# A change to a kernel

A Trainium2 kernel in raw Bass. Each change is traced through the code before it is run; then its result is given, and at the end why.

## The inputs

From the reference program:

~~~python
D_MODEL = 1024
BATCH = 1
SEQ = 256
DEPTH = 2
CHUNK = 64
N_EVEN = (DEPTH + 1) // 2
N_ODD = DEPTH // 2
EPS = 1e-6
NEG_INF = -1e30
HEAD_DIM = 64
A_HEADS = 8
A_KV_HEADS = 2
A_GROUP = A_HEADS // A_KV_HEADS
A_WINDOW = 128
A_WIN_CHUNKS = A_WINDOW // CHUNK
B_HEADS = 8
B_LEFT_CHUNKS = 8
B_MAX_REL = 256
A_Q_W = A_HEADS * HEAD_DIM
A_KV_W = A_KV_HEADS * HEAD_DIM
B_W = B_HEADS * HEAD_DIM
IN_W = A_Q_W + 2 * A_KV_W + 3 * B_W
IN_SPLITS = [A_Q_W, A_Q_W + A_KV_W, A_Q_W + 2 * A_KV_W, A_Q_W + 2 * A_KV_W + B_W, A_Q_W + 2 * A_KV_W + 2 * B_W]
MIX_W = A_Q_W + B_W
C_HEADS = 16
C_Q_LORA = 384
C_KV_LORA = 256
C_NOPE = 64
C_ROPE = 32
C_QK = C_NOPE + C_ROPE
C_V = 64
ROPE_THETA = 10000.0
Q_BLOCK = 128
D_FF = 2816
N_EXPERTS = 8
TOP_K = 2
EXPERT_FF = 3584
kernel_name = "hybrid_chunk_causal_swa_u2_mla_moe"
~~~

The reference program's inputs, by name, type and shape:

~~~text
x: float32 [1, 256, 1024]
ev_attn_norm: float32 [1, 1024]
ev_w_in: float32 [1, 1024, 2304]
ev_a_q_norm: float32 [1, 64]
ev_a_k_norm: float32 [1, 64]
ev_a_sinks: float32 [1, 8]
ev_b_q_norm: float32 [1, 64]
ev_b_k_norm: float32 [1, 64]
ev_b_rel_bias: float32 [1, 8, 513]
ev_w_out: float32 [1, 1024, 1024]
ev_ffn_norm: float32 [1, 1024]
ev_w_gate: float32 [1, 1024, 2816]
ev_w_up: float32 [1, 1024, 2816]
ev_w_down: float32 [1, 2816, 1024]
od_attn_norm: float32 [1, 1024]
od_w_dq: float32 [1, 1024, 384]
od_q_a_norm: float32 [1, 384]
od_w_uq: float32 [1, 384, 1536]
od_w_dkv: float32 [1, 1024, 288]
od_kv_a_norm: float32 [1, 256]
od_w_ukv: float32 [1, 256, 2048]
od_q_norm: float32 [1, 96]
od_k_norm: float32 [1, 96]
od_w_o: float32 [1, 1024, 1024]
od_ffn_norm: float32 [1, 1024]
od_router: float32 [1, 1024, 8]
od_e_gate: float32 [1, 8, 1024, 3584]
od_e_up: float32 [1, 8, 1024, 3584]
od_e_down: float32 [1, 8, 3584, 1024]
~~~

## The kernel

This version passes the check below. Parts that the changes do not touch are left out, as marked.

~~~python
from contextlib import ExitStack
import numpy as np
import concourse.bass as bass
from concourse import mybir
ALU = mybir.AluOpType
ACT = mybir.ActivationFunctionType
AX = mybir.AxisListType
F32 = mybir.dt.float32
F32R = mybir.dt.float32r
I32 = mybir.dt.int32
U32 = mybir.dt.uint32
P = 128
D = 1024
KD = D // P
# ... lines 15 to 20 left out
HD = 64
# ... lines 22 to 25 left out
C_QK = C_NOPE + C_ROPE
# ... lines 27 to 33 left out
PAIRS = N_EXP // 2
# ... lines 35 to 37 left out
RING = 7
PIECE = KD * NW
# ... lines 40 to 48 left out
E_RING = 8
E_PIECE = RING * PIECE // E_RING
E_KIND = 8
E_PIECES = 3 * E_KIND
E_UNITS = E_PIECE // NW
HALF_K = 14
# ... lines 55 to 64 left out
Q_GROUPS = ((0, 5), (5, 10), (10, 16))
# ... lines 66 to 78 left out
A_Q, A_K, A_V, B_Q, B_K, B_V = 0, 512, 640, 768, 1280, 1792
# ... lines 80 to 120 left out
def plan(w):
    pieces, quarters = [], []
    def add(stage, src, nk, n, place, kind="", c=0):
# ... lines 124 to 129 left out
    def cols(ap, c0, n):
        return ap[0, :, c0:c0 + n].rearrange("(k p) n -> p k n", p=P)
    for j, (c0, n) in enumerate(IN_COLS):
        add("in", cols(w["w_in"], c0, n), KD, n, j)
    for j in range(2):
        add("out", w["w_out"][0, j * NW:(j + 1) * NW, :].rearrange("(k p) n -> p k n", p=P), 4, D, j, "rows", j)
    place = 3
    chunks = [(c0, min(NW, D_FF - c0)) for c0 in range(0, D_FF, NW)]
    down = lambda c: w["w_down"][0, chunks[c][0]:sum(chunks[c]), :].rearrange("(k p) n -> p k n", p=P)
    for c, (c0, n) in enumerate(chunks):
        for kind, name in (("gate", "w_gate"), ("up", "w_up")):
            add("ffn", cols(w[name], c0, n), KD, n, place % RING, kind, c)
            place += 1
        for d in [c - 1] * (c > 0) + [c] * (c == len(chunks) - 1):
            add("ffn", down(d), chunks[d][1] // P, D, place % RING, "down", d)
# ... lines 145 to 149 left out
    for j, (stage, src, nk, n) in enumerate(small):
# ... lines 151 to 189 left out
def trunk(nc, a, out):
# ... lines 191 to 196 left out
    EQ = E_PIECES * E_UNITS // 2
# ... lines 198 to 203 left out
    with ExitStack() as ctx:
        def sb(name, shape, dt=F32):
            return ctx.enter_context(nc.sbuf_tensor(name, shape, dt))
        def sem(name):
            return ctx.enter_context(nc.semaphore(name))
# ... lines 209 to 211 left out
        flat = sb("flat", [P, 2 * TB * D])
        xres = flat[:, 0:TB * D].rearrange("p (t d) -> p t d", t=TB)
        h = sb("h", [P, TB, D])
# ... lines 215 to 218 left out
        gs = flat[:, TB * D:TB * D + TB * NW].rearrange("p (t n) -> p t n", t=TB)
        act_t = sb("act_t", [P, TB, NW])
        y = flat[:, TB * D + TB * NW:]
# ... lines 222 to 246 left out
        gsf = flat[:, TB * D:TB * D + TB * NW]
# ... lines 248 to 262 left out
        def q_squares(t, j):
            c0, c1 = (g * C_QK for g in Q_GROUPS[j])
            if t == 0:
                return hf[:, c0:c1]
            return gsf[:, c0:c1] if j < 2 else y[:, 0:c1 - c0]
# ... lines 268 to 278 left out
        e_arrived = [sem(f"e_arrived{i}") for i in range(E_RING)]
# ... lines 280 to 398 left out
        def k_pair(u, t):
            c = A_K if u == 0 else B_K + (2 * u - A_HEADS) * HD
            return proj[:, t, c:c + 2 * HD]
        def v_of(n, t):
            g = ORDER0[n]
            c = A_V + g // (A_HEADS // A_KV) * HD if g < A_HEADS else B_V + (g - A_HEADS) * HD
            return proj[:, t, c:c + HD]
        def turns_k(u):
            return u == 0 or u >= A_HEADS // 2
        def gate_bank(c):
            return (4, 6)[c] if c < 2 else 2 * (c % 2)
        LAST_CHUNK = (D_FF - 1) // NW
        def turns_after(p, q):
            if q != p["q0"] + 1:
                return None
            return 0 if p["kind"] == "gate" and p["c"] == 1 else \
                LAST_CHUNK if p["kind"] == "down" and p["c"] == LAST_CHUNK - 1 else None
        def hidden_at(c):
            return (aT_hi, aT_lo) if c < LAST_CHUNK else (hT_hi, hT_lo)
        def o_psum(g):
            r = 64 * (g % 2)
            return bank[7][r:r + 64, 0:SEQ]
        def o_bank(j, t):
            return bank[4 - 4 * j + t]
        first_o = pieces[stage_pieces("o")[0]]["q0"]
        route = sb("route", [P, 16, TB * N_EXP])
        pos_t = sb("pos_t", [P, TB, SLOTS + 1])
        gate_t = sb("gate_t", [P, TB, SLOTS + 1])
        cnt = sb("cnt", [P, 8, N_EXP])
        ids_f = sb("ids_f", [P, SLOTS + 2])
        ids = sb("ids", [1, SLOTS + 2], I32)
        cur = sb("cur", [P, TB])
        pick_t = sb("pick_t", [P, TB, 3])
        idx_t = sb("idx_t", [P, 3], U32)
        idx_next, idx_cur, zero_u = (idx_t[:, i:i + 1] for i in range(3))
        gates = sb("gates", [P, 7])
        lower = gates[:, 6:7]
        next_pair, cur_pair = gates[:, 0:2], gates[:, 2:4]
        gate_cur, rinv_cur, seen_rows, seen_y = (gates[:, i:i + 1] for i in range(2, 6))
        oh = act_t
        e_hi_at = [w_hi[:, p, :].rearrange("p (a n) -> p a n", a=8) for p in range(SPLITS)]
        e_hi_at += [hT_hi[:, :, CAP:2 * CAP]]
        e_lo_at = [w_lo[:, p, :].rearrange("p (a n) -> p a n", a=8) for p in range(SPLITS)]
        e_lo_at += [hT_lo[:, :, CAP:2 * CAP]]
        eT_hi = aT_hi[:, :, :].rearrange("p a n -> p (a n)")
        eT_lo = aT_lo[:, :, :].rearrange("p a n -> p (a n)")
        he = h[:, 0, :]
        ye = h[:, 1, :]
        ye_act = flat[:, 0:E_FF]
        n_act = flat[:, 0:E_FF // 2]
        n_actT = flat[:, E_FF // 2:E_FF]
        n_rowsT = flat[:, E_FF:E_FF + NW].rearrange("p (a n) -> p a n", a=4)
        ring_flat = ring[:, :, :].rearrange("p a b -> p (a b)")
        key, rank, narrow_by = (cnt[:, i, :] for i in (4, 5, 6))
        higher = kr[:, :, :].rearrange("p t n -> p (t n)").rearrange("p (e f) -> p e f", e=N_EXP)
        chosen = kr[:, :, :].rearrange("p t n -> p (t n)").rearrange("p (a b e) -> p a b e", a=PAIRS, b=2)
        spread = ones[:, :].rearrange("p (t j e) -> p t j e", t=TB, j=N_EXP)
        h_rows = nc.dram_tensor("h_rows", (SEQ, D), F32, kind="Internal").ap()
        h_halves = h_rows.rearrange("s (b d) -> (s b) d", b=2)
        out_halves = out[0].rearrange("s (b d) -> (s b) d", b=2)
        router = y[:, 0:KD * N_EXP]
        logitsT = y[0:N_EXP, NW:NW + SEQ]
        logits_done = sem("logits_done")
        logits_copied = sem("logits_copied")
        spare_ready = sem("spare_ready")
        mask_ready = sem("mask_ready")
        counted = sem("counted")
        route_ready = sem("route_ready")
        gain_row_loaded = sem("gain_row_loaded")
        cur_ready = sem("cur_ready")
        slot_ready = sem("slot_ready")
        e_hi = sem("e_hi")
        e_lo = sem("e_lo")
        e_silu = sem("e_silu")
        e_hidden = sem("e_hidden")
        e_turned = sem("e_turned")
        e_aT_hi = sem("e_aT_hi")
        e_aT_lo = sem("e_aT_lo")
        e_once = sem("e_once")
        n_rows = sem("n_rows")
# ... lines 479 to 484 stand in the diff
        sorted_ready = sem("sorted_ready")
        h_stored = sem("h_stored")
        x_stored = sem("x_stored")
        placed = sem("placed")
        idx_ready = sem("idx_ready")
        idx_taken = sem("idx_taken")
        gate_taken = sem("gate_taken")
        gathered = sem("gathered")
        rows_turned = sem("rows_turned")
        y_ready = sem("y_ready")
        scattered = sem("scattered")
        FACTOR = {"in": (NORM, rinv_ready, 1), "dq": (NORM, rinv_ready, 3), "dkv": (NORM, rinv_ready, 3),
                  "uq": (2, lat_rinv, 1), "ukv": (64, lat_rinv, 2)}
        HEAD_SUMS0 = 5
        SPLIT_FIRST = {1: "ffn", 2: "dq"}
        ROW_ENDS = [pieces[stage_pieces(s)[-1]]["q1"] - 1 for s in ("out", "ffn")]
        X_ADDS = {0: 0, 1: 4, 2: 8, 3: 12}
        TURNS = 16 * E_PIECES // E_RING
        def e_ring(i):
            return ring_flat[:, i % E_RING * E_PIECE:(i % E_RING + 1) * E_PIECE]
        def e_quarter(n):
            at = E_ORDER[n] * QUARTER % (E_RING * E_PIECE)
            return ring_flat[:, at:at + QUARTER]
        def upto(s, each, more):
            loop, fixed = s
            return each * fixed + more if loop is None else loop * each + (each * fixed + more)
        def piece_arrived(i):
            return 16 * (i // E_RING + 1)
        def split_of_piece(i):
            return NQ + last_use(i) + 1
        block = ctx.enter_context(nc.Block())
        @block.sync
        def _(sp):
            def load_rows(which):
                if which == "bias":
                    for dst, keys in ((bias0, P), (bias1, 2 * P)):
                        src = bass.AP(a["ev_b_rel_bias"].tensor, MAX_REL + 1 - P,
                                      [[1, P], [2 * MAX_REL + 1, B_HEADS], [1, keys]])
                        sp.dma_start(dst, src).then_inc(braw_loaded, 16)
                else:
                    sp.dma_start(sinks[:, :], a["ev_a_sinks"].to_broadcast([P, A_HEADS])).then_inc(rows_loaded, 16)
                    sp.dma_start(gq[:, :], a["od_q_norm"].to_broadcast([P, C_QK])).then_inc(rows_loaded, 16)
                    sp.dma_start(gk[:, :], a["od_k_norm"].to_broadcast([P, C_QK])).then_inc(rows_loaded, 16)
            sp.dma_start(cst[:, 0:C_TRI], const[:, 0:C_TRI]).then_inc(consts_loaded, 16)
            for half in range(2):
                cols = slice(half * NW, (half + 1) * NW)
                sp.dma_start(xres[:, :, cols], x_in[0].rearrange("(t p) d -> p t d", p=P)[:, :, cols])\
                  .then_inc(x_loaded[half], 16)
                for j in (2 * half, 2 * half + 1):
                    sp.dma_start(ring[:, 0, j * QUARTER:(j + 1) * QUARTER].rearrange("p (k n) -> p k n", k=2),
                                 pieces[0]["src"][:, 2 * j:2 * j + 2, :]).then_inc(first_arrived[j], 16)
            for n, p in enumerate(pieces):
                if n == 0:
                    continue
                if n == 1:
                    for j in range(4):
                        sp.dma_start(ring[:, 1, j * QUARTER:(j + 1) * QUARTER].rearrange("p (k n) -> p k n", k=2),
                                     p["src"][:, 2 * j:2 * j + 2, :])\
                          .then_inc(second_arrived[j] if j < 3 else arrived[p["place"]], 16)
                    sp.dma_start(cst[:, C_TRI:], const[:, C_TRI:]).then_inc(tables_loaded, 16)
                    load_rows("bias")
                    continue
                if n == 3:
                    load_rows("gains")
                before = [m for m in range(n) if pieces[m]["place"] == p["place"]]
                if before:
                    sp.wait_ge(lo_ready, pieces[before[-1]]["q1"])
                if p["stage"] == "ffn" and p["place"] >= 5 and all(pieces[m]["stage"] != "ffn" for m in before):
                    sp.wait_ge(pv_done, HEADS0)
                if p["stage"] == "ffn" and p["place"] == 2:
# ... lines 555 to 568 stand in the diff
                    sp.wait_ge(lo_ready, max(p["q1"] for p in pieces if p["place"] in under))
                    if 5 in under or 6 in under:
                        sp.wait_ge(pv_done, HEADS)
                else:
                    sp.wait_ge(lo_ready, split_of_piece(i - E_RING))
                load(0, i)
# ... lines 575 to 588 stand in the diff
                    if i < E_RING:
                        sp.wait_ge(n_used, upto(s, E_PIECES, E_PIECES - E_RING + i + 1))
                    else:
                        sp.wait_ge(lo_ready, upto(s, EQ, EQ + split_of_piece(i - E_RING)))
                    load(e, i)
            sp.wait_ge(route_ready, 1)
            over = sp.value_load(ids[0:1, OVER_AT:OVER_AT + 1], min_val=0, max_val=OVER)
            sp.wait_ge(spare_ready, 1)
            last = over + (PAIRS - 1)
            for pair in range(PLAIN):
                load_narrow((None, pair))
                load_wide((None, pair))
# ... lines 601 to 607 stand in the diff
            return bank[b][:, half * SEQ:(half + 1) * SEQ]
        def late_bank(k):
            return bank[(2, 3, 0, 5)[k - KD // 2]]
        def experts_pe(pe, three, turn_norm):
            def idle_matmuls(n):
                for _ in range(n):
                    pe.matmul(bank[6][:, :], aT_hi[:, 1, 0:P], aT_hi[:, 1:3, :].rearrange("p a n -> p (a n)"),
                              start=True, stop=True)
            def logits(k):
                pe.wait_ge(hT_lo_ready, 3 * KD + k + 1)
                es = slice(k * N_EXP, (k + 1) * N_EXP)
                return three(bank[4][0:N_EXP, 0:SEQ], aT_hi[:, 0, es], aT_lo[:, 0, es], hT_hi[:, k, :], hT_lo[:, k, :],
                             k == 0, k == KD - 1)
            for k in range(KD // 2):
                logits(k)
            for t in range(TB):
                pe.wait_ge(x_added, X_ADDS[3] - TB + t + 1)
                for k in range(KD // 2, KD):
                    mm = pe.transpose(late_bank(k)[:, t * P:(t + 1) * P], xres[:, t, k * P:(k + 1) * P], ident)
                    if t == TB - 1:
                        mm.then_inc(hT_turned, 1)
            idle_matmuls(3)
            for k in range(KD // 2, KD):
                mm = logits(k)
            mm.then_inc(logits_done, 1)
            pe.wait_ge(logits_copied, 1)
            for t in range(TB):
                mm = pe.transpose(bank[4][:, SEQ + t * N_EXP:SEQ + (t + 1) * N_EXP],
                                  logitsT[:, t * P:(t + 1) * P], ident[0:N_EXP, 0:N_EXP])
            mm.then_inc(logits_done, 1)
            idle_matmuls(9)
            pe.wait_ge(mask_ready, 1)
            mask = lambda t: route[:, 0, t * N_EXP:(t + 1) * N_EXP]
            tri = cst[:, C_TRI:C_TRI + P]
            pe.matmul(bank[5][:, 0:8], tri, mask(0), start=True, stop=True)
            pe.matmul(bank[5][:, 8:16], ones[:, :], mask(0), start=True, stop=False)
            pe.matmul(bank[5][:, 8:16], tri, mask(1), start=False, stop=True)
            pe.matmul(bank[5][:, 16:24], ones[:, :], mask(0), start=True, stop=False)
            pe.matmul(bank[5][:, 16:24], ones[:, :], mask(1), start=False, stop=True).then_inc(counted, 1)
            idle_matmuls(6)
            def first_rows():
                pe.wait_ge(h_ready, 2)
                pe.wait_ge(first_hot, 1)
                for k in range(KD):
                    for t in range(TB):
                        mm = pe.matmul(bank[1 + k // 4 * 2][:, (k % 4) * P:(k % 4 + 1) * P],
                                       h[:, t, k * P:(k + 1) * P], oh[:, t, 0:CAP], start=(t == 0), stop=(t == 1))
                    if k % 4 == 3:
                        mm.then_inc(rows_turned, 1)
            def place():
                for t in range(TB):
                    mm = pe.matmul(bank[7][:, 0:3], oh[:, t, 0:CAP], pick_t[:, t, :], start=(t == 0), stop=(t == 1))
                mm.then_inc(placed, 1)
            def turn_rows():
                for k in range(KD):
                    mm = pe.transpose(bank[1 + k // 4 * 2][:, (k % 4) * P:(k % 4 + 1) * P],
                                      he[:, k * P:(k + 1) * P], ident)
                    if k % 4 == 3:
                        mm.then_inc(rows_turned, 1)
            def out(b):
                return bank[b][:, :].rearrange("p (a n) -> p a n", a=4)
            def quarter(s, n):
                pe.wait_ge(lo_ready, upto(s, EQ, NQ + n + 1))
                for m, u in enumerate(units_at(n)):
                    wh, wl = (at[place_of(n)][:, 4 * m:4 * m + 4, :] for at in (e_hi_at, e_lo_at))
                    kind, k, b = unit_of(u)
                    if kind == "down":
                        half = slice(k % 8 * P, (k % 8 + 1) * P)
                        mm = three(out(D_BANK[b]), eT_hi[:, half], eT_lo[:, half], wh, wl, k == 0, k == 2 * HALF_K - 1)
                    else:
                        mm = three(out((G_BANK if kind == "gate" else U_BANK)[b]), hT_hi[:, k, 0:CAP], hT_lo[:, k, 0:CAP],
                                   wh, wl, k == 0, b in ended_banks(kind, n))
                mm.then_inc(quarter_used, 1)
            def wide(s):
                def turn(g):
                    pe.wait_ge(e_hidden, upto(s, E_UNITS, 4 if g < 3 else E_UNITS))
                    for b in range(4):
                        half, r = divmod(4 * g + b, HALF_K)
                        at = half * HALF_K * P
                        mm = pe.transpose(bank[T_BANK[g % 2]][:, b * P:(b + 1) * P],
                                          ye_act[:, at + r:at + HALF_K * P:HALF_K], ident)
                    mm.then_inc(e_turned, 1)
                up0 = E_KIND * E_UNITS // 2
                down0 = 2 * up0
                for n in range(EQ):
                    if n in (0, 2):
                        pe.wait_ge(e_lo, upto(s, 2, n // 2 + 1))
                    if n == 3:
                        pe.wait_ge(gate_taken, upto(s, 2, 1))
                    if n == up0:
                        pe.wait_ge(idx_ready, upto(s, 2, 2))
                    if up0 <= n < up0 + 4:
                        pe.wait_ge(e_silu, upto(s, E_UNITS, min(2 * (n - up0) + 1, E_UNITS - 1)))
                    if n == down0 - 1:
                        pe.wait_ge(e_silu, upto(s, E_UNITS, E_UNITS))
                        turn(0)
                    if n >= down0 and (n - down0) % 4 == 0:
                        pe.wait_ge(e_aT_lo, upto(s, 7, (n - down0) // 4 + 1))
                    quarter(s, n)
                    if n >= down0 and (n - down0) % 4 == 1 and n + 4 < EQ:
                        turn((n - down0) // 4 + 1)
                    if n == 18:
                        pe.wait_ge(slot_ready, upto(s, 2, 2))
                        place()
                    if n == 72:
                        pe.wait_ge(gathered, upto(s, 32, 16))
# ... lines 714 to 720 stand in the diff
                    for b in range(tiles):
                        half, r = divmod(first + b, HALF_K // 2)
                        at = half * HALF_K * P // 2
                        mm = pe.transpose(bank[N_T_BANK[g % 2]][:, b * P:(b + 1) * P],
                                          n_act[:, at + r:at + HALF_K * P // 2:HALF_K // 2], ident)
                    mm.then_inc(n_turned, 1)
                def both(dst, n, left, rights, first, final):
                    for g in range(2):
                        mm = pe.matmul(dst[g * CAP_N:(g + 1) * CAP_N, 0:n], left, rights[g], start=first, stop=final)
                    return mm
                def here(i):
                    pe.wait_ge(e_arrived[i % E_RING], upto(s, 2 * TURNS, TURNS + piece_arrived(i)))
                pe.wait_ge(n_rows, upto(s, 1, 1))
                for i in range(2 * E_KIND):
                    up, k = divmod(i, E_KIND)
                    here(i)
                    if i == E_KIND:
                        pe.wait_ge(y_ready, upto(s, 2, 1))
                        pe.wait_ge(idx_ready, upto(s, 2, 3))
                    w = e_ring(i).rearrange("p (m g) -> p g m", g=2)
                    left = n_rowsT[:, k % 4, k // 4 * CAP_N:(k // 4 + 1) * CAP_N]
                    for b, (at, n) in enumerate(N_BLOCKS):
                        mm = both(bank[4 * up + b], n, left, [w[:, g, at:at + n] for g in range(2)], k == 0, k == KD - 1)
                        if k == KD - 1 and b < 3:
                            mm.then_inc(n_block, 1)
                    mm.then_inc(n_used, 1)
                    if i == 5:
                        pe.wait_ge(slot_ready, upto(s, 2, 3))
                        place()
                turn(0)
                pe.wait_ge(n_hidden, upto(s, 4, 3))
                for k in range(2 * HALF_K):
# ... lines 753 to 758 stand in the diff
                    at = k * D
                    mm = both(bank[N_D_BANK], NW, left, [ring_flat[:, at + g * NW:at + (g + 1) * NW] for g in range(2)],
                              k == 0, k == 2 * HALF_K - 1)
                    if any((E_UNITS * (j + 1) - 1) // 2 == k for j in range(E_KIND)):
                        mm.then_inc(n_used, 1)
                    if k % 8 == 2 and k + 8 < 2 * HALF_K + 4:
                        turn(k // 8 + 1)
                    if k == 20:
                        pe.wait_ge(gathered, upto(s, 32, 32))
                        turn_rows()
            first_rows()
            pe.wait_ge(slot_ready, 1)
            place()
            pe.wait_ge(route_ready, 1)
            over = pe.value_load(ids[0:1, OVER_AT:OVER_AT + 1], min_val=0, max_val=OVER)
            last = over + (PAIRS - 1)
            wide((None, 0))
            for pair in range(PLAIN):
                narrow((None, pair))
                wide((None, pair + 1))
# ... lines 779 to 785 stand in the diff
            def three(dst, hi, lo, whi, wlo, first, final):
                pe.matmul(dst, hi, whi, start=first, stop=False)
                pe.matmul(dst, lo, whi, start=False, stop=False)
                return pe.matmul(dst, hi, wlo, start=False, stop=final)
            def product(q, dst, s_hi, s_lo, ks=None):
                n, k0, kn = quarters[q]
                p = pieces[n]
                pe.wait_ge(lo_ready, q + 1)
                if n in normed:
                    pe.wait_ge(hT_lo_ready, KD * normed[n] + k0 + kn)
                for k in ks or range(k0, k0 + kn):
                    for o in range(0, p["n"], NW):
                        for t in range(TB):
                            m = min(NW, p["n"] - o)
                            at = (k - k0) * p["n"] + o
                            mm = three(dst(t, o // NW)[:, 0:m], s_hi(k, t), s_lo(k, t),
                                       w_hi[:, q % SPLITS, at:at + m], w_lo[:, q % SPLITS, at:at + m],
                                       *flags(p, k))
                        if q in ROW_ENDS and o == 0 and k + 1 == k0 + kn:
                            mm.then_inc(first_half, 1)
                if ks is None or k0 + kn - 1 in ks:
                    mm.then_inc(quarter_used, 1)
                return mm
            def flags(p, k):
                if p["kind"] == "rows":
                    return k == 0 and p["c"] == 0, k == p["nk"] - 1 and p["c"] == 1
                if p["kind"] != "down":
                    return k == 0, k == p["nk"] - 1
                lastc = max(x["c"] for x in pieces if x["kind"] == "down")
                return k == 0 and p["c"] == 0, k == p["nk"] - 1 and p["c"] == lastc
            def sT(buf):
                return lambda k, t: buf[:, k, t * P:(t + 1) * P]
            def norm_bank(n, b):
                return bank[b + 2 * (n == 3)]
            def turn_norm(n, banks=range(4)):
                for b in banks:
                    if n == 0:
                        pe.wait_ge(x_loaded[b // 2], 16)
                    else:
                        pe.wait_ge(x_added, X_ADDS[n] - 2 * TB + TB * (b // 2 + 1))
                    for kk in range(2):
                        for t in range(TB):
                            k = 2 * b + kk
                            at = kk * SEQ + t * P
                            mm = pe.transpose(norm_bank(n, b)[:, at:at + P], xres[:, t, k * P:(k + 1) * P], ident)
                    mm.then_inc(hT_turned, 1)
            def turn_latents(ks, src, of):
                pe.wait_ge(copied_act, of["na"])
                pe.wait_ge(copied_dve, of["nd"])
                for k in ks:
                    for t in range(TB):
                        mm = pe.transpose(lat_at(k)[:, t * P:(t + 1) * P],
                                          src[:, t, (k - ks[0]) * P:(k - ks[0] + 1) * P], ident)
                mm.then_inc(lat_turned, 1)
            def o_tile(n):
                j, k0 = O_ORDER[n // 2]
                k = k0 + n % 2
                if k == 0:
                    pe.wait_ge(copied_act, lin[stage_lin("ukv")[-1][0]]["na"])
                    pe.wait_ge(copied_dve, lin[stage_lin("ukv")[-1][0]]["nd"])
                pe.wait_ge(o_lo, HEADS0 + 2 * k + 2)
                product(first_o + n // 2, lambda t, half: o_bank(j, t), sT(hT_hi), sT(hT_lo), (k,))
            def projection(stage, s_hi, s_lo, first=0, last=NW):
                for i, c in stage_lin(stage)[first:last]:
                    if i >= 2:
                        prev = lin[i - 2]
                        pe.wait_ge(copied_act, prev["na"])
                        pe.wait_ge(copied_dve, prev["nd"])
                    p = pieces[c["piece"]]
                    for q in range(p["q0"], p["q1"]):
                        product(q, lambda t, half: bank[4 + 2 * (i % 2) + t], s_hi, s_lo)
                        if stage == "dkv" and q == p["q0"]:
                            turn_latents(range(3), lat, lin[i - 1])
                        if stage == "uq" and c["j"] == 0 and q == p["q1"] - 1:
                            turn_latents(range(3, 5), lkv, lin[i - 1])
            def keys_values(first, last):
                projection("ukv", lambda k, t: aT_hi[:, 3 + k, t * P:(t + 1) * P],
                           lambda k, t: aT_lo[:, 3 + k, t * P:(t + 1) * P], first, last)
            def in_quarter(q):
                i = quarters[q][0]
# ... lines 866 to 1057 left out
        def experts_act(act, link):
# ... lines 1059 to 1074 left out
            def first_split(q):
                if new_piece(q):
                    act.wait_ge(e_arrived[piece_at(q)], 16)
# ... lines 1078 to 1081 left out
            act.activation(ss[:, 2:2 + TB], ss[:, 0:TB], ACT.Identity, bias=eps[:, 0:1], scale=1.0 / D)
# ... lines 1083 to 1091 left out
            for t in range(TB):
                o = act.activation(rt[:, NORM + t:NORM + t + 1], ss[:, NORM + t:NORM + t + 1], ACT.Sqrt,
                                   bias=ss[:, 2 + t:3 + t], scale=1.0 / D)
# ... lines 1095 to 1117 left out
            def split(s, n):
                i = piece_at(n)
                if new_piece(n):
                    act.wait_ge(e_arrived[i % E_RING], upto(s, 2 * TURNS, piece_arrived(i)))
# ... lines 1122 to 1159 left out
            def narrow(s, after):
                act.wait_ge(gate_taken, upto(s, 2, 2))
                for b, (at, n) in enumerate(N_BLOCKS):
                    if b < 3:
                        act.wait_ge(n_block, upto(s, 6, b + 1))
                    else:
                        act.wait_ge(n_used, upto(s, E_PIECES, E_KIND))
                    act.activation(n_act[:, at:at + n], bank[b][:, 0:n], ACT.Silu, scale=rinv_cur).then_inc(n_silu, 1)
                for g, (first, tiles) in enumerate(N_TURNS):
                    act.wait_ge(n_turned, upto(s, 4, g + 1))
                    act.activation(n_actT[:, first * P:(first + tiles) * P], bank[N_T_BANK[g % 2]][:, 0:tiles * P],
                                   ACT.Copy).then_inc(n_actT_ready, 1)
                take_gathered(upto(s, 4, 5))
                if after:
                    for n in range(2):
                        split(after, n)
                act.wait_ge(n_used, upto(s, E_PIECES, E_PIECES))
                act.wait_ge(gate_taken, upto(s, 2, 2))
                act.wait_ge(idx_taken, upto(s, 2, 2))
                act.activation(ye[:, 0:NW], bank[N_D_BANK][:, :], ACT.Copy, scale=gate_cur).then_inc(y_ready, 1)
                next_pair_taken(s, 1)
                if after:
                    for n in range(2, AHEAD):
                        split(after, n)
            last = over + (PAIRS - 1)
            wide((None, 0))
            for pair in range(PLAIN):
                narrow((None, pair), (None, pair + 1))
                wide((None, pair + 1))
            with act.Fori(0, over + (PAIRS - 1 - PLAIN)) as u:
                narrow((u, PLAIN), (u, PLAIN + 1))
                wide((u, PLAIN + 1))
            narrow((last, 0), None)
        @block.scalar
        def _(act):
# ... lines 1195 to 1220 left out
            def square_sums(n):
# ... lines 1222 to 1230 left out
                act.activation(rt[:, NORM:NORM + TB], ss[:, NORM:NORM + TB], ACT.Sqrt, bias=eps[:, 0:1],
                               scale=1.0 / D).then_inc(norm_sqrt, 1)
# ... lines 1233 to 1274 left out
            def squares(i):
# ... lines 1276 to 1286 left out
                c0, c1 = b_cols[i]
                act.activation(sq_b[i].rearrange("p (t n) -> p t n", t=TB), proj[:, :, c0:c1], ACT.Square)\
# ... lines 1289 to 1455 left out
            def query_square(t, j):
# ... lines 1457 to 1461 left out
                c0, c1 = (g * C_QK for g in Q_GROUPS[j])
                act.activation(q_squares(t, j), qc[:, t, c0:c1], ACT.Square).then_inc(squared, 1)
# ... lines 1464 to 1501 left out
            def head_sqrts(c0, c1):
                act.activation(rt[:, c0:c1], ss[:, c0:c1], ACT.Sqrt, bias=eps[:, 0:1], scale=1.0 / C_QK)\
# ... lines 1504 to 1515 left out
        def rope(eng, v, turned, table, link):
            half = C_ROPE // 2
            n = v.shape[1]
# ... lines 1519 to 1528 left out
        def experts_dve(dve, projection, split_to, link):
# ... lines 1530 to 1691 left out
            def narrow(s, after):
                dve.wait_ge(spare_ready, 1)
                next_cur(s, 1)
                for t in range(TB):
                    o = dve.tensor_scalar(oh[:, t, 0:CAP], iota, cur[:, t:t + 1], None, ALU.is_equal)
                o.then_inc(slot_ready, 1)
                placed_again(s, 1)
                take_placed()
                for b, (at, n) in enumerate(N_BLOCKS):
                    if b < 3:
                        dve.wait_ge(n_block, upto(s, 6, b + 4))
                    else:
                        dve.wait_ge(n_used, upto(s, E_PIECES, 2 * E_KIND))
                    dve.wait_ge(n_silu, upto(s, 4, b + 1))
                    dve.scalar_tensor_tensor(n_act[:, at:at + n], bank[4 + b][:, 0:n], rinv_cur, n_act[:, at:at + n],
                                             ALU.mult, ALU.mult).then_inc(n_hidden, 1)
                take_gathered(upto(s, 2, 3))
                if after:
                    for n in range(AHEAD):
                        split(after, n)
            last = over + (PAIRS - 1)
            wide((None, 0))
            for pair in range(PLAIN):
                narrow((None, pair), (None, pair + 1))
                wide((None, pair + 1))
            with dve.Fori(0, over + (PAIRS - 1 - PLAIN)) as u:
                narrow((u, PLAIN), (u, PLAIN + 1))
                wide((u, PLAIN + 1))
            narrow((last, 0), None)
        @block.vector
        def _(dve):
# ... lines 1723 to 1791 left out
            def sums(i):
# ... lines 1793 to 1806 left out
                c0, c1 = ((c - B_Q) // HD for c in b_cols[i])
                dve.tensor_reduce(ss[:, 20:52].rearrange("p (t n) -> p t n", t=TB)[:, :, c0:c1],
# ... lines 1809 to 1820 left out
            def add_mask(raw, c0, keys):
                m = cst[:, c0:c0 + keys][:, ::-1].unsqueeze(1).to_broadcast([P, B_HEADS, keys])
# ... lines 1823 to 2052 left out
            def key_rope(c0, n):
                for t in range(TB):
                    at = c0 + n * t
# ... lines 2056 to 2087 left out
        def _(pool):
# ... lines 2089 to 2148 left out
            pool.dma_start(acf[:, 0:D], a["od_ffn_norm"].to_broadcast([P, D])).then_inc(gain_row_loaded, 16)
            pool.dma_start(router.rearrange("p (k e) -> p k e", e=N_EXP),
                           a["od_router"][0].rearrange("(k p) e -> p k e", p=P)).then_inc(gain_row_loaded, 16)
            def gather(dst, src):
                pool.indirect_dma_start(dst, None, src, bass.IndirectOffsetOnAxis(ap=idx_next, axis=0),
                                        bounds_check=src.shape[0] - 1, oob_is_err=False).then_inc(gathered, 16)
# ... lines 2155 to 2213 left out
            def exchange(s, slot, dst, rows, to, results):
# ... lines 2215 to 2220 left out
                pool.indirect_dma_start(to, bass.IndirectOffsetOnAxis(ap=idx_cur, axis=0), results, None,
                                        bounds_check=to.shape[0] - 1, oob_is_err=False, compute_op=ALU.add)\
# ... lines 2223 to 2228 left out
            def narrow(s):
                exchange(s, 1, he, h_rows, out_halves, ye[:, 0:NW])
            last = over + (PAIRS - 1)
            wide((None, 0))
            for pair in range(PLAIN):
                narrow((None, pair))
                wide((None, pair + 1))
            with pool.Fori(0, over + (PAIRS - 1 - PLAIN)) as u:
                narrow((u, PLAIN))
                wide((u, PLAIN + 1))
            narrow((last, 0))
# ... lines 2240 to 2243 left out
def kernel(**inputs):
# ... lines 2245 to 2251 left out
    for name, v in given.items():
        arrays[f"in_{name}_dram"] = v
        args[name] = nc.dram_tensor(f"in_{name}_dram", v.shape, mybir.dt.from_np(v.dtype), kind="ExternalInput").ap()
    out = nc.dram_tensor("out_0_dram", (1, SEQ, D), F32, kind="ExternalOutput").ap()
# ... lines 2256 to 2258 left out
~~~

## The check

Each version is built for the chip and then run in the instruction-level simulator with its race detector on. The run must end, and the outputs must be finite and agree with the reference within bounds. A version can fail by a data race, a semaphore race, a deadlock, NaN or inf, wrong values, a read of memory that it has not written, or a refusal by the build. The simulator fills memory that was never written with NaN and refuses most reads of bytes that still belong to an earlier tile.

## Change 1, to the kernel above

~~~diff
--- before.py
+++ after.py
@@ -479,6 +479,7 @@
         n_used = sem("n_used")
         n_silu = sem("n_silu")
         n_block = sem("n_block")
+        rest_arrived = sem("rest_arrived")
         n_hidden = sem("n_hidden")
         n_turned = sem("n_turned")
         n_actT_ready = sem("n_actT_ready")
@@ -555,14 +556,17 @@
                     sp.wait_ge(head_ss, HEAD_SUMS0)
                 dst = ring[:, p["place"], 0:p["nk"] * p["n"]].rearrange("p (k n) -> p k n", k=p["nk"])
                 sp.dma_start(dst, p["src"]).then_inc(arrived[p["place"]], 16)
-            def load(e, i):
+            def load(e, i, parted=False):
                 kind, j = ("gate", "up", "down")[i // E_KIND], i % E_KIND
                 if kind == "down":
                     src = a["od_e_down"][0, bass.ds(e, 1), :, :].rearrange("o (h p r) n -> p (o h) (r n)", h=2, p=P)
                     src = src[:, j // 4, j % 4 * E_PIECE:(j % 4 + 1) * E_PIECE]
                 else:
                     src = a["od_e_" + kind][0, bass.ds(e, 1), j * P:(j + 1) * P, :].rearrange("o p n -> p (o n)")
-                sp.dma_start(e_ring(i), src).then_inc(e_arrived[i % E_RING], 16)
+                cuts = (0, E_PIECE - D, E_PIECE) if parted and i == E_PIECES - 1 else (0, E_PIECE)
+                for c0, c1 in zip(cuts, cuts[1:]):
+                    sp.dma_start(e_ring(i)[:, c0:c1], src[:, c0:c1] if len(src.shape) == 2 else src[:, :, c0:c1])\
+                      .then_inc(rest_arrived if c0 else e_arrived[i % E_RING], 16)
             for i in range(E_PIECES):
                 if i < E_RING:
                     under = {i * E_PIECE // PIECE, ((i + 1) * E_PIECE - 1) // PIECE}
@@ -575,14 +579,14 @@
                 if i == E_RING - 1:
                     sp.wait_ge(x_added, X_ADDS[3])
                     sp.dma_start(out[0].rearrange("(t p) d -> p t d", p=P), xres[:, :, :]).then_inc(x_stored, 16)
-            def load_narrow(s):
+            def load_narrow(s, parted=False):
                 e = sp.value_load(ids[0:1, bass.ds(upto(s, 2, 1), 1)], min_val=0, max_val=N_EXP - 1)
                 for i in range(E_PIECES):
                     if i < E_RING:
                         sp.wait_ge(lo_ready, upto(s, EQ, split_of_piece(E_PIECES - E_RING + i)))
                     else:
                         sp.wait_ge(n_used, upto(s, E_PIECES, i - E_RING + 1))
-                    load(e, i)
+                    load(e, i, parted)
             def load_wide(s):
                 e = sp.value_load(ids[0:1, bass.ds(upto(s, 2, 2), 1)], min_val=0, max_val=N_EXP - 1)
                 for i in range(E_PIECES):
@@ -601,7 +605,7 @@
             with sp.Fori(0, over + (PAIRS - 1 - PLAIN)) as u:
                 load_narrow((u, PLAIN))
                 load_wide((u, PLAIN))
-            load_narrow((last, 0))
+            load_narrow((last, 0), True)
             sp.wait_ge(x_stored, 16)
         def lat_at(k):
             b, half = (k // 2, k % 2) if k < 3 else (2, k - 3)
@@ -714,7 +718,7 @@
                         for b in range(4):
                             mm = pe.transpose(bank[0][:, b * P:(b + 1) * P], he[:, b * P:(b + 1) * P], ident)
                         mm.then_inc(rows_turned, 2)
-            def narrow(s):
+            def narrow(s, parted=False):
                 def turn(g):
                     pe.wait_ge(n_hidden, upto(s, 4, 2 if g == 0 else 4))
                     first, tiles = N_TURNS[g]
@@ -753,6 +757,8 @@
                     i = 2 * E_KIND + (2 * k + 1) // E_UNITS
                     if k == 0 or (2 * k + 1) // E_UNITS != (2 * k - 1) // E_UNITS:
                         here(i)
+                    if parted and k == 2 * HALF_K - 1:
+                        pe.wait_ge(rest_arrived, 16)
                     if k % 8 == 0:
                         pe.wait_ge(n_actT_ready, upto(s, 4, k // 8 + 1))
                     left = n_actT[:, k // 2 * P + k % 2 * CAP_N:k // 2 * P + (k % 2 + 1) * CAP_N]
@@ -779,7 +785,7 @@
             with pe.Fori(0, over + (PAIRS - 1 - PLAIN)) as u:
                 narrow((u, PLAIN))
                 wide((u, PLAIN + 1))
-            narrow((last, 0))
+            narrow((last, 0), True)
         @block.tensor
         def _(pe):
             normed = {stage_pieces(s)[0]: n for n, s in enumerate(("in", "ffn", "dq"))}
~~~

### Trace

1. The hunks, in diff order:
 - A semaphore `rest_arrived` is created.
 - `load` gains `parted=False` and a `cuts` loop. It touches the destination `e_ring(i)`, the source `src`, `e_arrived[i % E_RING]` and `rest_arrived`.
 - SP `load_narrow` gains `parted` and passes it to `load`.
 - SP's last call becomes `load_narrow((last, 0), True)`.
 - PE `narrow` gains `parted`.
 - At `k == 2 * HALF_K - 1`, PE may wait for `rest_arrived` to reach 16.
 - PE's last call becomes `narrow((last, 0), True)`.

2. Constants. `cols = slice(half * NW, (half + 1) * NW)` over two halves of D = 1024 gives NW = 512. PIECE = 8 * 512 = 4096, E_PIECE = 7 * 4096 / 8 = 3584, E_UNITS = 7, E_PIECES = 24, and TURNS = 16 * 24 / 8 = 48. The ring holds 8 * 3584 = 28672 elements per partition, which equals 28 * 1024. One round of down pieces therefore fills it exactly, with row k at `at = k * D`.

3. The name `rest_arrived`. It is made beside `n_block`, before `block = ctx.enter_context(nc.Block())`, so both the SP and PE closures see it. The core has 256 semaphores, of which some are reserved. The total in use cannot be formed, because many declarations are left out; the printed ones stay below that figure, and the change adds one.

4. Unparted calls of `load`: `load(0, i)` and `load(e, i)` in the wide path. `cuts` is `(0, E_PIECE)`, so `zip` yields one pair (0, 3584). The destination is `e_ring(i)[:, 0:3584]`, which is the whole piece, and c0 = 0 selects `e_arrived[i % E_RING]`. That is the old DMA with the old increment. Inside the Fori loop `load_narrow((u, PLAIN))` leaves `parted` False, so `rest_arrived` does not grow there.

5. The parted call. Pieces 0 to 22 fail `i == E_PIECES - 1` and stay whole. For i = 23, cuts = (0, 2560, 3584), giving two DMAs: columns 0:2560 add 16 to `e_arrived[7]`, and columns 2560:3584 add 16 to `rest_arrived`. Are the shapes legal? The kind is `("gate", "up", "down")[23 // 8]` = down, with j = 7. The source after rearrange is [128, 2, 14 * 1024], and `src[:, j // 4, j % 4 * E_PIECE:...]` takes half 1, columns 10752:14336. If the integer index drops its dimension, the result is [128, 3584] and `src[:, c0:c1]` applies. If it keeps the dimension, the other branch `src[:, :, c0:c1]` cuts the same last axis. Each part has 128 partitions and contiguous rows of 2560 and 1024 fp32, matching the destination slices. The dynamic expert offset in `bass.ds(e, 1)` belongs to an earlier dimension and is already sliced further in the old code.

6. Which bytes does each part hold? Piece 23 lies in ring slot 23 % 8 = 7, at 7 * 3584 = 25088 to 28672. The first part ends at 25088 + 2560 = 27648. Row 27 starts at 27 * 1024 = 27648 and ends at 28672. The second part is thus row 27 exactly.

7. PE, down loop, `i = 2 * E_KIND + (2 * k + 1) // E_UNITS`.
 - First trips: k = 0 gives i = 16 and `here(16)`. k = 3 gives 7 // 7 = 1 against 5 // 7 = 0, so `here(17)`.
 - Middle: k = 14 gives 29 // 7 = 4 against 27 // 7 = 3, so `here(20)`.
 - Last: k = 24 gives 49 // 7 = 7 against 47 // 7 = 6, so `here(23)`. k = 25, 26 and 27 give 7 with no new `here`.
 
 Row 24 covers 24576:25600, across pieces 22 and 23. Piece 22 was awaited at k = 21 (43 // 7 = 6 against 41 // 7 = 5). Rows 25 and 26 end at 26624 and 27648. All of them lie within the first part of piece 23.

8. Does row 27 get its wait before its first read? At k = 27 the new line `pe.wait_ge(rest_arrived, 16)` stands ahead of `mm = both(...)`, whose rights are `ring_flat[:, at + g * NW:at + (g + 1) * NW]` at 27648 and 28160. Both `both` matmuls for this row come after it on the same engine. The Trainium skill's DMA page states that only the full 16 means all data has landed. A single DMA ever increments `rest_arrived`, so no other transfer can fill that count. This closes the read.

9. The value that `here(23)` waits for: `upto(s, 96, 48 + piece_arrived(23))`, where piece_arrived is 16 * (2 + 1) = 48. For s = (last, 0) this is 96 * last + 96. Slot 7 receives pieces 7, 15 and 23 per expert, 48 per turn, and one increment per piece remains. The count still reaches its old total, and now it certifies the first part only, which suffices for k = 24 to 26.

10. Could the early write of the tail overwrite something still being read? Before either DMA, SP executes `sp.wait_ge(n_used, upto(s, E_PIECES, i - E_RING + 1))`, which for i = 23 needs 16 in this turn. Piece 15, the previous holder of slot 7, increments `n_used` as its sixteenth through `mm.then_inc(n_used, 1)` after its matmuls. One wait precedes both DMAs, so the tail is covered as well.

11. Do the two writes, or the tail write and the earlier matmuls, conflict? The tail occupies 27648:28672, and rows 24 to 26 read up to 27648, so the ranges are disjoint. The order in which the two DMAs finish does not matter, because each has its own semaphore.

12. Deadlock question: does PE's new wait stand in the path of anything SP needs? Both DMAs are issued back to back after `n_used` 16, which PE signals in the up phase, before the down loop begins. Nothing in SP depends on the final `n_used` before the tail is issued. The flags match: SP and PE each pass True only for `(last, 0)`, outside their Fori loops, so the wait occurs once for one 16.

13. Other readers of slot 7. ACT and DVE `split` runs inside `narrow` only under `if after:`, and both final calls are `narrow((last, 0), None)`. No split follows the last piece. The last `n_used` increment, at k = (7 * 8 - 1) // 2 = 27, still follows the row 27 matmuls, so ACT's wait for `E_PIECES` keeps its meaning.

14. Neighbours on PE at k = 27: 27 % 8 = 3, so neither the `n_actT_ready` wait nor `turn` fires there. The order of PSUM accumulation in `bank[N_D_BANK]` is unchanged, with stop at k = 27.

15. Weighing: no fault appears. The riskiest new access is PE's read of row 27 at 27648:28672, which `e_arrived[7]` no longer covers. `pe.wait_ge(rest_arrived, 16)` closes it, and the `n_used` wait closes the overwrite. What remains open is only the unprinted semaphore total. The forecast is that the version passes.

Verdict before the run: it passes the check (chance of passing: 95 in 100).

### Result

The version passed the check. It also gave the right result on a Trainium2 chip.

## Why change 1 passed

A near version failed with a semaphore race:

~~~text
SemaphoreRace: PE (I-7440) waits for semaphore $114 e_arrived7 >= 384, which can be met by SP (I-1175) (incremented it to 384) and also by SP (I-1180) (incremented it to 400): on hardware the wait may pass after either.
~~~

From that version to this one:

~~~diff
--- before.py
+++ after.py
@@ -480,4 +480,5 @@
         n_silu = sem("n_silu")
         n_block = sem("n_block")
+        rest_arrived = sem("rest_arrived")
         n_hidden = sem("n_hidden")
         n_turned = sem("n_turned")
@@ -566,5 +567,5 @@
                 for c0, c1 in zip(cuts, cuts[1:]):
                     sp.dma_start(e_ring(i)[:, c0:c1], src[:, c0:c1] if len(src.shape) == 2 else src[:, :, c0:c1])\
-                      .then_inc(e_arrived[i % E_RING], 16)
+                      .then_inc(rest_arrived if c0 else e_arrived[i % E_RING], 16)
             for i in range(E_PIECES):
                 if i < E_RING:
@@ -758,5 +759,5 @@
                         here(i)
                     if parted and k == 2 * HALF_K - 1:
-                        pe.wait_ge(e_arrived[i % E_RING], upto(s, 2 * TURNS, TURNS + piece_arrived(i) + 16))
+                        pe.wait_ge(rest_arrived, 16)
                     if k % 8 == 0:
                         pe.wait_ge(n_actT_ready, upto(s, 4, k // 8 + 1))
~~~

The weak point is `here(23)` at k = 24. With piece 23 cut in two, a wait on `e_arrived[7]` must certify columns 0:2560. The line that keeps it right is `.then_inc(rest_arrived if c0 else e_arrived[i % E_RING], 16)`: of piece 23's two parts in the last narrow turn, only the first raises `e_arrived[7]`, to 96 * last + 96. The message's 384 fits last = 3.

In the near version both parts raised `e_arrived7`, to 384 and then 400. They are issued back to back with no wait between them. The message says PE's wait for `>= 384` can be met by either increment. It does not print the DMAs' operands, but the cut in `load` makes SP (I-1175) and SP (I-1180) very likely the two parts. The later wait for 16 more, at k = 27, did nothing for the earlier one.

The rule comes from the message and from the Trainium skill's page on DMA: with two DMAs in flight on one semaphore, early engine completions of the second can fill the count before the first has landed. Rows 24 to 26 could then be read stale; on a chip this is not run for the near version.

Here `pe.wait_ge(rest_arrived, 16)` has a single DMA behind it and stands before row 27's matmuls.

The trace in hindsight. The forecast was right. Step 9 decided it: `e_arrived[7]` keeps its old total and certifies the first part only. Step 8 adds that one DMA alone raises `rest_arrived`, so no other transfer can fill that count, and step 11 that the parts may finish in either order because each has its own semaphore. That is the hazard the near version met.



The recount agrees: row 27 is 27648:28672, `here(23)` falls at k = 24, and 96 * 3 + 96 = 384 as in the message. Step 3 left the semaphore total open and step 5 left open whether the integer index drops its dimension; the version built and ran, so neither blocks it.

To carry over. When one DMA is cut in two and a consumer waits for the first part separately, check that the second part, unless its increment is ordered after the first part's or after that wait, raises a different semaphore; a higher count on the shared one does not protect the earlier wait.
